# Attention-to-output-projection handover in a two-half sliding-window attention layer: longer spill with deferred fourth row block, lookahead limits, earlier allocation of the last weight column, and work moved to GpSimd

A Trainium2 kernel in Tile, reviewed for correctness before it was run.

## The reference

~~~python
import math
import jax, jax.numpy as jnp
from jax import lax
import numpy as np
D_MODEL = 2048
BATCH = 1
SEQ = 1024
DEPTH = 1
N_MIXERS = 3
HEAD_DIM = 64
N_HEADS = D_MODEL // HEAD_DIM
BRANCH = N_HEADS * HEAD_DIM
N_KV_A = N_HEADS // 8
KV_A = N_KV_A * HEAD_DIM
WINDOW = 128
BLOCK = 128
NORM_EPS = 1e-6
NEG = -1e30
A_COLS = BRANCH + 2 * KV_A + BRANCH
B_COLS = 4 * BRANCH
C_COLS = 4 * BRANCH + N_HEADS
kernel_name = "hybrid_swa_stickbreak_fox_trunk"
def _n_layers_of(kind):
    return sum(1 for i in range(DEPTH) if i % N_MIXERS == kind)
def _alibi_slopes(n):
    return jnp.asarray(2.0 ** (-8.0 * np.arange(1, n + 1, dtype=np.float32) / n), dtype=jnp.float32)
def rmsnorm(x, g):
    xf = x.astype(jnp.float32)
    r = lax.rsqrt(jnp.mean(xf * xf, axis=-1, keepdims=True) + NORM_EPS)
    return (xf * r * g.astype(jnp.float32)).astype(x.dtype)
def swa_sink_mixer(h, w_in, sinks):
    B, S, _ = h.shape
    nb = S // BLOCK
    G = N_HEADS // N_KV_A
    q, k, v, z = jnp.split(h @ w_in, [BRANCH, BRANCH + KV_A, BRANCH + 2 * KV_A], axis=-1)
    q = q.reshape(B, nb, BLOCK, N_KV_A, G, HEAD_DIM).astype(jnp.float32)
    k = k.reshape(B, nb, BLOCK, N_KV_A, HEAD_DIM).astype(jnp.float32)
    v = v.reshape(B, nb, BLOCK, N_KV_A, HEAD_DIM).astype(jnp.float32)
    def band(a):
        prev = jnp.concatenate([jnp.zeros_like(a[:, :1]), a[:, :-1]], axis=1)
        return jnp.concatenate([prev, a], axis=2)
    kb, vb = band(k), band(v)
    scores = jnp.einsum('bnqhgd,bnkhd->bnhgqk', q, kb) * (HEAD_DIM ** -0.5)
    qi = jnp.arange(BLOCK)[:, None]
    kj = jnp.arange(2 * BLOCK)[None, :]
    dist = (qi + BLOCK - kj).astype(jnp.float32)
    s_pos = jnp.arange(nb)[:, None, None] * BLOCK - BLOCK + kj[None]
    valid = (dist >= 0) & (dist < WINDOW) & (s_pos >= 0)
    slopes = _alibi_slopes(N_HEADS).reshape(N_KV_A, G)
    scores = scores - slopes[:, :, None, None] * dist
    scores = jnp.where(valid[None, :, None, None], scores, NEG)
    sink = sinks.astype(jnp.float32).reshape(N_KV_A, G)
    sink_col = jnp.broadcast_to(sink[None, None, :, :, None, None], scores.shape[:-1] + (1,))
    p = jax.nn.softmax(jnp.concatenate([scores, sink_col], axis=-1), axis=-1)[..., :-1]
    o = jnp.einsum('bnhgqk,bnkhd->bnqhgd', p, vb).reshape(B, S, BRANCH)
    return o, z
def stick_breaking_mixer(h, w_in):
    B, S, _ = h.shape
    nb = S // BLOCK
    q, k, v, z = jnp.split(h @ w_in, 4, axis=-1)
    q = q.reshape(B, nb, BLOCK, N_HEADS, HEAD_DIM).transpose(1, 0, 3, 2, 4).astype(jnp.float32)
    k = k.reshape(B, S, N_HEADS, HEAD_DIM).astype(jnp.float32)
    v = v.reshape(B, S, N_HEADS, HEAD_DIM).astype(jnp.float32)
    s_pos = jnp.arange(S)
    scale = HEAD_DIM ** -0.5
    def block(args):
        qb, n = args
        t_pos = n * BLOCK + jnp.arange(BLOCK)
        logits = jnp.einsum('bhqd,bshd->bhqs', qb, k) * scale
        before = s_pos[None, :] < t_pos[:, None]
        log_fail = jnp.where(before, jax.nn.log_sigmoid(-logits), 0.0)
        incl = lax.cumsum(log_fail, axis=3, reverse=True)
        suffix = jnp.concatenate([incl[..., 1:], jnp.zeros_like(incl[..., :1])], axis=-1)
        a = jnp.where(before, jnp.exp(jax.nn.log_sigmoid(logits) + suffix), 0.0)
        return jnp.einsum('bhqs,bshd->bqhd', a, v)
    o = lax.map(block, (q, jnp.arange(nb)))
    o = o.transpose(1, 0, 2, 3, 4).reshape(B, S, BRANCH)
    return o, z
def forgetting_mixer(h, w_in, b_f):
    B, S, _ = h.shape
    nb = S // BLOCK
    q, k, v, z, f_logit = jnp.split(h @ w_in, [BRANCH, 2 * BRANCH, 3 * BRANCH, 4 * BRANCH], axis=-1)
    log_f = jax.nn.log_sigmoid(f_logit.astype(jnp.float32) + b_f.astype(jnp.float32))
    cum = lax.cumsum(log_f, axis=1).transpose(0, 2, 1)
    q = q.reshape(B, nb, BLOCK, N_HEADS, HEAD_DIM).transpose(1, 0, 3, 2, 4).astype(jnp.float32)
    cq = cum.reshape(B, N_HEADS, nb, BLOCK).transpose(2, 0, 1, 3)
    k = k.reshape(B, S, N_HEADS, HEAD_DIM).astype(jnp.float32)
    v = v.reshape(B, S, N_HEADS, HEAD_DIM).astype(jnp.float32)
    s_pos = jnp.arange(S)
    scale = HEAD_DIM ** -0.5
    def block(args):
        qb, cqb, n = args
        t_pos = n * BLOCK + jnp.arange(BLOCK)
        logits = jnp.einsum('bhqd,bshd->bhqs', qb, k) * scale + cqb[..., :, None] - cum[:, :, None, :]
        causal = s_pos[None, :] <= t_pos[:, None]
        p = jax.nn.softmax(jnp.where(causal, logits, NEG), axis=-1)
        return jnp.einsum('bhqs,bshd->bqhd', p, v)
    o = lax.map(block, (q, cq, jnp.arange(nb)))
    o = o.transpose(1, 0, 2, 3, 4).reshape(B, S, BRANCH)
    return o, z
def setup_inputs(seed: int = 0) -> dict:
    key = jax.random.key(seed)
    ks = jax.random.split(key, 12)
    n_a, n_b, n_c = _n_layers_of(0), _n_layers_of(1), _n_layers_of(2)
    f32 = jnp.float32
    nrm = jax.random.normal
    return {
        "x": nrm(ks[0], (BATCH, SEQ, D_MODEL), f32),
        "g_pre": 1.0 + 0.02 * nrm(ks[1], (DEPTH, D_MODEL), f32),
        "g_post": 1.0 + 0.02 * nrm(ks[2], (DEPTH, D_MODEL), f32),
        "w_in_a": nrm(ks[3], (n_a, D_MODEL, A_COLS), f32) * D_MODEL ** -0.5,
        "w_out_a": nrm(ks[4], (n_a, BRANCH, D_MODEL), f32) * BRANCH ** -0.5,
        "sinks_a": 0.5 * nrm(ks[5], (n_a, N_HEADS), f32),
        "w_in_b": nrm(ks[6], (n_b, D_MODEL, B_COLS), f32) * D_MODEL ** -0.5,
        "w_out_b": nrm(ks[7], (n_b, BRANCH, D_MODEL), f32) * BRANCH ** -0.5,
        "w_in_c": nrm(ks[8], (n_c, D_MODEL, C_COLS), f32) * D_MODEL ** -0.5,
        "b_f_c": 1.0 + 5.0 * jax.random.uniform(ks[9], (n_c, N_HEADS), f32),
        "w_out_c": nrm(ks[10], (n_c, BRANCH, D_MODEL), f32) * BRANCH ** -0.5,
    }
def reference(x, g_pre, g_post, w_in_a, w_out_a, sinks_a, w_in_b, w_out_b, w_in_c, b_f_c, w_out_c):
    for i in range(DEPTH):
        kind, j = i % N_MIXERS, i // N_MIXERS
        h = rmsnorm(x, g_pre[i])
        if kind == 0:
            o, z = swa_sink_mixer(h, w_in_a[j], sinks_a[j])
            w_out = w_out_a[j]
        elif kind == 1:
            o, z = stick_breaking_mixer(h, w_in_b[j])
            w_out = w_out_b[j]
        else:
            o, z = forgetting_mixer(h, w_in_c[j], b_f_c[j])
            w_out = w_out_c[j]
        y = (o.astype(z.dtype) * jax.nn.silu(z)) @ w_out
        x = x + rmsnorm(y, g_post[i])
    return x
_drawn_inputs = setup_inputs
def setup_inputs(seed=0):
    import zlib
    import numpy as np
    out = dict(_drawn_inputs(seed))
    spreads = {}
    factors = {}
    for name, (base, spread) in spreads.items():
        noise = np.random.default_rng([zlib.crc32(name.encode()), seed]).standard_normal(out[name].shape)
        drawn = base * np.exp(spread * noise) if base else spread * noise
        out[name] = __import__('jax').numpy.asarray(drawn.astype(out[name].dtype))
    for name, factor in factors.items():
        out[name] = (out[name] * factor).astype(out[name].dtype)
    return out
~~~

## The kernel before

This version passed the check below.

~~~python
from contextlib import ExitStack
import numpy as np
import concourse.bass as bass
import concourse.tile as tile
from concourse import mybir
from concourse.masks import make_identity
from concourse._compat import with_exitstack
F32 = mybir.dt.float32
F32R = mybir.dt.float32r
BF16 = mybir.dt.bfloat16
I32 = mybir.dt.int32
U32 = mybir.dt.uint32
AF = mybir.ActivationFunctionType
ALU = mybir.AluOpType
AX = mybir.AxisListType
P = 128
D = 2048
SEQ = 1024
HALF = 512
NB = HALF // P
KC = D // P
NH = 32
HD = 64
NKV = 4
NPAIR = NH // 2
COL_K = D
COL_V = D + NKV * HD
COL_Z = D + 2 * NKV * HD
EPS = 1e-6
BIG = 1e30
QUAD = 4
NQUAD = NH // QUAD
QTR = P // QUAD
WIN = P + QTR
SLOPES = [float(s) for s in 2.0 ** (-8.0 * np.arange(1, QUAD + 1, dtype=np.float32) / NH)]
RAW_BUFS = 4
SPLIT_BUFS = 3
G_BUFS = 4
LOOK_SPLIT = 2
LOOK_W = 3
LO_BUFS = 6
LOOK_DMA = 5
WARM = 8
F_BUFS = 1
SQ_SLOT, FIN_SLOT, FIN_STEP = 12, 10, 7
W_BUFS = 3
PD_BUFS = 4
S_BUFS, O_BUFS = 3, 1
SPILL = 13
OUT_SLOT = 128 + SPILL
QSL, ZSL = ((4, 7), (8, 9)), (11, 15)
SSL, TSL, FSL, VSL = 8, 12, 16, (18, 15)
MOVES = "AADPAADPAADAAADP"
PRE_PARTS = (122, 124, 126)
PIN_FROM = 125
TSL_LAST, VSL_LAST = 14, ((18, 18, 18, 16), (18, 17, 16, 16))
@with_exitstack
def tile_swa_layer(
    ctx: ExitStack,
    tc: tile.TileContext,
    x: bass.AP,
    g_pre: bass.AP,
    g_post: bass.AP,
    w_in: bass.AP,
    w_out: bass.AP,
    sinks: bass.AP,
    out: bass.AP,
):
    nc = tc.nc
    xf = x.rearrange("b s d -> (b s) d")
    of = out.rearrange("b s d -> (b s) d")
    w1 = w_in.rearrange("o k c -> (o k) c")
    w2 = w_out.rearrange("o k c -> (o k) c")
    const = ctx.enter_context(tc.tile_pool(name="const", bufs=1))
    kvp = ctx.enter_context(tc.tile_pool(name="kvp", bufs=1))
    hp = ctx.enter_context(tc.tile_pool(name="hp", bufs=1))
    up = ctx.enter_context(tc.tile_pool(name="up", bufs=1))
    gp = ctx.enter_context(tc.tile_pool(name="gp", bufs=RAW_BUFS))
    sm = ctx.enter_context(tc.tile_pool(name="sm", bufs=4))
    dram = ctx.enter_context(tc.tile_pool(name="dram", bufs=1, space=bass.MemoryType.DRAM))
    ps = ctx.enter_context(tc.tile_pool(name="ps", bufs=2, space=bass.MemoryType.PSUM))
    ident = const.tile([P, P], F32, name="ident")
    make_identity(nc, ident)
    qrows = [slice(QTR * a, QTR * (a + 1)) for a in range(QUAD)]
    setup = tc.tile_pool(name="setup", bufs=1)
    stp = setup.__enter__()
    maskf = stp.tile([P, QTR], F32, name="maskf")
    nc.gpsimd.memset(maskf, 1.0)
    disti = stp.tile([P, P], I32, name="disti")
    for rows in qrows:
        nc.gpsimd.affine_select(
            out=maskf[rows], in_=maskf[rows], pattern=[[1, QTR]], compare_op=ALU.is_gt, fill=0.0, base=0,
            channel_multiplier=-1,
        )
        nc.gpsimd.iota(disti[rows], pattern=[[-1, P]], base=P - QTR, channel_multiplier=1)
    mask = const.tile([P, QTR], U32, name="mask")
    nc.vector.tensor_copy(mask, maskf)
    distb = const.tile([P, P], F32, name="distb")
    nc.vector.tensor_copy(distb, disti)
    nc.vector.scalar_tensor_tensor(
        distb[:, P - QTR :], maskf, float(P), distb[:, P - QTR :], op0=ALU.mult, op1=ALU.add
    )
    for a, rows in enumerate(qrows):
        nc.vector.tensor_scalar(distb[rows], distb[rows], SLOPES[a], None, op0=ALU.mult)
    setup.__exit__(None, None, None)
    big = const.tile([P, 1], F32, name="big")
    nc.vector.memset(big, BIG)
    mhalf = const.tile([P, 1], F32, name="mhalf")
    nc.vector.memset(mhalf, -0.5)
    sinks_all = const.tile([P, NQUAD, QUAD], F32, name="sinks_all")
    nsink = const.tile([P, NQUAD], F32, name="nsink")
    ssp = const.tile([P, 2, NB, 4], F32, name="ssp")
    r2 = const.tile([P, 2, NB], F32, name="r2")
    ssx = const.tile([P, NB, 4], F32, name="ssx")
    rcol = const.tile([P, NB], F32, name="rcol")
    rhalf = const.tile([P, NB], F32, name="rhalf")
    rrow = const.tile([P, HALF], F32, name="rrow")
    ssx1 = const.tile([P, NB, 4], F32, name="ssx1")
    rcol1 = const.tile([P, NB], F32, name="rcol1")
    gcol = const.tile([P, KC], F32, name="gcol")
    k_x = kvp.tile([P, NKV, 2, 5, P], F32R, tag="k", name="k_x")
    v_n = kvp.tile([P, 5, NKV, P], F32R, tag="vn", name="v_n")
    v_s = kvp.tile([P, NB, NKV, P], F32R, tag="vs", name="v_s")
    nc.gpsimd.memset(v_n[:, 0, :, :].bitcast(F32), 0.0)
    nc.gpsimd.memset(k_x[:, :, :, 0, :].bitcast(F32), 0.0)
    y_dram = dram.tile([HALF, D], F32, name="y_dram")
    def rsqrt(dst, ss, rest=EPS):
        n = dst.shape[1]
        v = sm.tile([P, n], F32, tag="rs_v", name="rs_v")
        nc.vector.tensor_scalar(v, ss, 1.0 / D, rest, op0=ALU.mult, op1=ALU.add)
        r0 = sm.tile([P, n], F32, tag="rs_r", name="rs_r")
        nc.gpsimd.tensor_tensor(r0, v, mhalf.broadcast_to([P, n]) if n > 1 else mhalf, op=ALU.pow)
        w = sm.tile([P, n], F32, tag="rs_w", name="rs_w")
        nc.vector.scalar_tensor_tensor(w, r0, -0.5, r0, op0=ALU.mult, op1=ALU.mult)
        nc.vector.tensor_tensor(w, w, v, op=ALU.mult)
        nc.vector.scalar_tensor_tensor(dst, w, 1.5, r0, op0=ALU.add, op1=ALU.mult)
    def src_in(col, g):
        return w1[g * 512 : (g + 1) * 512, col : col + P].rearrange("(k p) c -> p k c", p=P)
    def src_v(g):
        return w1[g * 256 : (g + 1) * 256, COL_V : COL_V + 256].rearrange("(k p) c -> p k c", p=P)
    def src_out(c, k):
        return w2[k * P : (k + 1) * P, c * 512 : (c + 1) * 512]
    stream = []
    for half in range(2):
        for g in range(8):
            stream.append((src_v(g), 2, "v", ("v", g)))
        for t in range(2):
            for g in range(4):
                stream.append((src_in(COL_K + t * P, g), 4, "k", ("k", t, g)))
        for p in range(0, NPAIR, 2):
            for col in (p * P, (p + 1) * P, COL_Z + p * P, COL_Z + (p + 1) * P):
                for g in range(4):
                    stream.append((src_in(col, g), 4, "in", ("in", col, g)))
        for c in range(3 if half else 4):
            for k in range(KC):
                stream.append((src_out(c, k), 1, "out", ("out", c, k)))
                if half and c and k % 2:
                    kl = 8 * (c - 1) + k // 2
                    stream.append((src_out(3, kl), 1, kl, ("out", 3, kl)))
    state = {"dma": 0, "split": 0, "use": 0, "part": 0, "take": 0, "pin": False}
    raws, splits = {}, {}
    wl = []
    kept = {}
    def lo_tile():
        return gp.tile([P, 512], F32R, tag="g_lo", name="g_lo", bufs=LO_BUFS)
    def pump_dma(limit):
        while state["dma"] < min(limit, len(stream)):
            i = state["dma"]
            src, nk, kind, key = stream[i]
            raw = gp.tile([P, 512], F32, tag="raw", name="raw")
            nc.sync.dma_start(raw.rearrange("p (k c) -> p k c", k=nk) if nk > 1 else raw, src)
            lo = None
            if key in kept:
                lo = wl[1][:, kind, :] if isinstance(kind, int) else lo_tile()
                nc.sync.dma_start(lo.bitcast(F32), kept[key])
            raws[i] = (raw, lo)
            state["dma"] += 1
    def pump_split(limit):
        while state["split"] < min(limit, len(stream)):
            i = state["split"]
            pump_dma(i + 1)
            raw, lo = raws.pop(i)
            kind, key = stream[i][2:]
            if isinstance(kind, int):
                hi = wl[0][:, kind, :]
            else:
                hi = gp.tile([P, 512], F32R, tag="g_hi", name="g_hi", bufs=G_BUFS)
            nc.scalar.copy(hi, raw)
            if lo is None:
                lo = lo_tile()
                nc.vector.tensor_tensor(lo, raw, hi.bitcast(F32), op=ALU.subtract)
                kept[key] = dram.tile([P, 512], F32, name=f"lo{i}")
                nc.sync.dma_start(kept[key], lo.bitcast(F32))
            splits[i] = (hi, lo)
            state["split"] += 1
    def next_granule(look_split=LOOK_W, look_dma=LOOK_DMA):
        while isinstance(stream[state["use"]][2], int):
            state["use"] += 1
        i = state["use"]
        state["use"] += 1
        pump_split(i + 1 + look_split)
        pump_dma(i + 1 + look_dma)
        return splits.pop(i)
    def x_src(half, c0, c1):
        return xf[half * HALF : (half + 1) * HALF, c0:c1].rearrange("(b p) c -> p b c", p=P)
    def x_transpose(xs, k, h):
        pt = ps.tile([P, NB, P], F32, tag="o" if k % 4 == 3 else "s", name="pt_x", bufs=O_BUFS if k % 4 == 3 else S_BUFS)
        for b in range(NB):
            nc.tensor.transpose(pt[:, b, :], xs[:, b, :], ident)
        pt = pt.rearrange("p b t -> p (b t)")
        nc.scalar.activation(h[0][:, k, :], pt, AF.Copy, scale=gcol[:, k : k + 1])
        nc.vector.scalar_tensor_tensor(
            h[1][:, k, :], pt, gcol[:, k : k + 1], h[0][:, k, :].bitcast(F32), op0=ALU.mult, op1=ALU.subtract
        )
    def x_square(xs, c, junks, pin):
        for b in range(NB):
            acc = ssx[:, b, c : c + 1]
            if b < 2:
                pin(nc.scalar.activation(junks[0], xs[:, b, :], AF.Square, accum_out=acc))
            else:
                pin(
                    nc.vector.tensor_tensor_reduce(
                        out=junks[1], in0=xs[:, b, :], in1=xs[:, b, :], scale=1.0, scalar=0.0,
                        op0=ALU.mult, op1=ALU.add, accum_out=acc,
                    )
                )
    def x_scales(ss, r):
        ms = sm.tile([P, NB], F32, tag="ms", name="ms")
        nc.vector.tensor_reduce(ms, ss, axis=AX.X, op=ALU.add)
        rsqrt(r, ms)
    def x_row(r, dst):
        pt = ps.tile([P, NB, P], F32, tag="o", name="pt_r", bufs=O_BUFS)
        for b in range(NB):
            nc.tensor.transpose(pt[:, b, :], r[:, b : b + 1].broadcast_to([P, P]), ident)
        nc.scalar.copy(dst, pt.rearrange("p b t -> p (b t)"))
    def broadcast_row(dst, row):
        nc.sync.dma_start(dst, row.broadcast_to([P, dst.shape[1]]))
    def v_evac(pv, b, half):
        src = pv.rearrange("p (k d) -> p k d", d=HD)
        r = 0.5 if half else rhalf[:, b : b + 1]
        vh = v_n[:, b + 1, :, 0:HD]
        nc.scalar.activation(vh, src, AF.Copy, scale=r)
        nc.vector.scalar_tensor_tensor(
            v_n[:, b + 1, :, HD:P], src, r, vh.bitcast(F32), op0=ALU.mult, op1=ALU.subtract
        )
        nc.gpsimd.tensor_copy(v_s[0:HD, b], v_n[HD:P, b].bitcast(F32))
        nc.gpsimd.tensor_copy(v_s[HD:P, b], v_n[0:HD, b + 1].bitcast(F32))
    def v_diff(pool, kv):
        y = pool.tile([P, 2, NB, P], F32R, tag="vy", name="v_y", bufs=1)
        d = pool.tile([P, NB, P], F32, tag="vd", name="v_d", bufs=1)
        nc.gpsimd.tensor_tensor(
            d, v_n[:, 0:NB, kv, :].bitcast(F32), v_n[:, 1 : NB + 1, kv, :].bitcast(F32), op=ALU.subtract
        )
        nc.gpsimd.tensor_tensor(d[:, :, 0:HD], d[:, :, 0:HD], d[:, :, HD:P], op=ALU.add)
        for i, rows in enumerate((slice(0, HD), slice(HD, P))):
            src = d[rows, :, 0:HD]
            yh, yl = y[rows, i, :, 0:HD], y[rows, i, :, HD:P]
            nc.gpsimd.tensor_copy(yh, src)
            nc.gpsimd.tensor_tensor(yl, src, yh.bitcast(F32), op=ALU.subtract)
            other = slice(HD, P) if i == 0 else slice(0, HD)
            nc.gpsimd.tensor_copy(y[other, i], y[rows, i].bitcast(F32))
        return y
    def k_evac(pk, t, half):
        k32 = pk
        if not half:
            k32 = gp.tile([P, 512], F32, tag="tmp", name="k32", bufs=1)
            nc.vector.tensor_tensor(k32, pk, rrow, op=ALU.mult)
        pk3 = k32.rearrange("p (b j) -> p b j", j=P)
        for i in range(2):
            kv = 2 * t + i
            src = pk3[i * HD : (i + 1) * HD]
            here, there = slice(i * HD, (i + 1) * HD), slice((1 - i) * HD, (2 - i) * HD)
            kh, kl = k_x[here, kv, 0, 1:5, :], k_x[here, kv, 1, 1:5, :]
            nc.scalar.copy(kh, src)
            nc.vector.tensor_copy(k_x[there, kv, 0, 1:5, :], kh.bitcast(F32))
            nc.vector.tensor_tensor(kl, src, kh.bitcast(F32), op=ALU.subtract)
            nc.vector.tensor_copy(k_x[there, kv, 1, 1:5, :], kl.bitcast(F32))
    def passes(gr, h):
        return ((gr[0], h[0]), (gr[1], h[0]), (gr[0], h[1]))
    def mm(*args, **kw):
        ins = nc.tensor.matmul(*args, **kw)
        if state["pin"]:
            tc.keep_in_program_order(ins)
    def in_slot(acc, h, g, fresh, done):
        gr = next_granule()
        for i in range(4):
            k = g * 4 + i
            for j, (w, hh) in enumerate(passes(gr, h)):
                mm(
                    acc,
                    lhsT=w[:, i * P : (i + 1) * P],
                    rhs=hh[:, k, :],
                    start=fresh and i == 0 and j == 0,
                    stop=done and i == 3 and j == 2,
                )
    def att_scores(a, half, b, s, e):
        i = a["quad"]
        kv = i // 2
        s_ps = ps.tile([P, 512], F32, tag="s", name="s_ps", bufs=S_BUFS)
        s3 = s_ps[:, 0 : 2 * WIN].rearrange("p (l c) -> p l c", c=WIN)
        if s == 0 and e == 0:
            a["t", b] = a["pool"].tile([P, 2, 2, P + 1], F32, tag="t", name="t", bufs=2)
            a["m", b] = sm.tile([P, 2, 2], F32, tag="m", name="m")
            a["den", b] = sm.tile([P, 2, 2], F32, tag="den", name="den")
            nc.gpsimd.tensor_copy(
                a["t", b][:, :, :, P : P + 1], nsink[:, i : i + 1].unsqueeze(2).unsqueeze(3).broadcast_to([P, 2, 2, 1])
            )
        t, m, den = a["t", b][:, s, e], a["m", b][:, s, e : e + 1], a["den", b][:, s, e : e + 1]
        q0 = (2 * s + e) * QTR
        mm(
            s3,
            lhsT=a["q", b // 2][:, 4 * (b % 2) + 2 * s + e, :, :].rearrange("p a i -> p (a i)"),
            rhs=k_x[:, kv].rearrange("p l b j -> p l (b j)")[:, :, b * P + q0 : b * P + q0 + WIN],
            start=True,
            stop=True,
        )
        if half == 0 and b == 0:
            if P - q0 > QTR:
                nc.vector.memset(s3[:, 0, QTR : P - q0], BIG)
            nc.vector.copy_predicated(s3[:, 0, P:], mask, big.broadcast_to([P, QTR]))
        else:
            nc.vector.copy_predicated(s3[:, :, P:], mask.unsqueeze(1).broadcast_to([P, 2, QTR]), s3[:, :, 0:QTR])
        nc.vector.scalar_tensor_tensor(t[:, 0:P], distb, 2.0 ** -i, s3[:, 1, QTR:], op0=ALU.mult, op1=ALU.add)
        nc.vector.tensor_tensor_reduce(
            out=t[:, 0:P],
            in0=s3[:, 0, QTR:],
            in1=t[:, 0:P],
            scale=1.0,
            scalar=nsink[:, i : i + 1],
            op0=ALU.add,
            op1=ALU.min,
            accum_out=m,
        )
        nc.scalar.activation(t, t, AF.Exp, bias=m, scale=-1.0, accum_out=den)
    def att_transpose(a, half, b, fast):
        pool = a["pool"]
        t, den = a.pop(("t", b)), a.pop(("den", b))
        rec = sm.tile([P, 2, 2], F32, tag="rec", name="rec")
        nc.vector.reciprocal(rec, den)
        wb = 2 if half else W_BUFS
        w = pool.tile([P, QUAD, 2, 2, QTR], F32, tag="w", name="w", bufs=wb)
        for e, dst, src, n in ((0, 0, QTR, 3), (0, 3, 0, 1), (1, 0, 0, 4)):
            if half:
                nc.vector.tensor_tensor(
                    w[:, dst : dst + n, :, e, :].rearrange("p g s i -> p s g i"),
                    t[:, :, e, src : src + n * QTR].rearrange("p s (g i) -> p s g i", i=QTR),
                    rec[:, :, e : e + 1].unsqueeze(3).broadcast_to([P, 2, n, QTR]),
                    op=ALU.mult,
                )
                continue
            for s in range(2):
                nc.scalar.activation(
                    w[:, dst : dst + n, s, e, :],
                    t[:, s, e, src : src + n * QTR].rearrange("p (g i) -> p g i", i=QTR),
                    AF.Copy, scale=rec[:, s, e : e + 1],
                )
        wt = pool.tile([P, QUAD, P], F32, tag="w", name="wt", bufs=wb)
        nc.vector.transpose(wt.rearrange("p g c -> p (g c)"), w.rearrange("p g s e i -> p (g s e i)"))
        x = pool.tile([P, QUAD, P], F32, tag="w", name="px", bufs=wb)
        if fast:
            for n in range(QUAD * QUAD):
                k, c = divmod(n, QUAD)
                copy = {"A": nc.scalar.copy, "P": nc.gpsimd.tensor_copy, "D": nc.vector.tensor_copy}[MOVES[n]]
                copy(x[qrows[3 - k], c, :], wt[qrows[c], 3 - k, :])
        else:
            pd = dram.tile([P, QUAD * P], F32, tag="pd", name="pd", bufs=PD_BUFS)
            nc.sync.dma_start(pd, wt.rearrange("p g c -> p (g c)"))
            src = pd.rearrange("(c i) (k j) -> k i c j", i=QTR, j=P)
            for k in range(QUAD):
                nc.sync.dma_start(x[qrows[k]], src[k])
        a["x", b] = x
        if fast:
            att_parts(a, half, b, lambda ins: ins)
    def att_parts(a, half, b, pin):
        pool = a["pool"]
        x = a.pop(("x", b))
        f = pool.tile([P, 2, QUAD, P], F32R, tag="f", name="f", bufs=F_BUFS)
        g = pool.tile([P, QUAD, P], F32R, tag="g", name="g", bufs=1)
        pin(nc.scalar.copy(f[:, 0], x))
        pin(nc.vector.tensor_tensor(f[:, 1], x, f[:, 0].bitcast(F32), op=ALU.subtract))
        first = half == 0 and b == 0
        for l, dst in () if first else ((0, slice(HD, P)), (1, slice(0, HD))):
            nc.gpsimd.affine_select(
                out=g[dst].rearrange("p a (s i) -> p (a s) i", i=HD),
                in_=f[HD:P, l].rearrange("p a (s i) -> p (a s) i", i=HD).bitcast(F32),
                pattern=[[0, 2 * QUAD], [-1, HD]], compare_op=ALU.is_gt, fill=0.0, base=0, channel_multiplier=1,
            )
        a["f", b] = (f, g)
    def att_values(a, half, b):
        i = a["quad"]
        kv = i // 2
        pool = a["pool"]
        f, g = a.pop(("f", b))
        y = a["y"]
        o_ps = ps.tile([P, 4, 2, HD], F32, tag="o", name="o_ps", bufs=O_BUFS)
        flat = o_ps.rearrange("p a h i -> p (a h i)")
        for s in range(2):
            v = v_n[:, b + 1, kv, :] if s else v_s[:, b, kv, :]
            cols = slice(s * HD, (s + 1) * HD)
            terms = ((v, f[:, 0, :, cols]), (v, f[:, 1, :, cols]), (y[:, s, b, :], g[:, :, cols]))
            if half == 0 and b == 0:
                terms = terms[:2]
            for j, (lhsT, rhs) in enumerate(terms):
                ins = nc.tensor.matmul(
                    flat[:, s * 256 : (s + 1) * 256].rearrange("p (a i) -> p a i", i=HD), lhsT=lhsT, rhs=rhs,
                    start=s == 0 and j == 0, stop=j + 1 == len(terms), skip_group_check=True,
                )
                if s or j or state["pin"]:
                    tc.keep_in_program_order(ins)
        oc = pool.tile([P, 4, HD], F32, tag="oc", name="oc", bufs=1)
        s = pool.tile([P, 2, 2, HD], F32, tag="sb", name="s_o", bufs=1)
        s4 = s.rearrange("p s e i -> p (s e) i")
        nc.scalar.copy(oc[0:HD], o_ps[HD:P, :, 0, :])
        nc.scalar.copy(oc[HD:P], o_ps[0:HD, :, 1, :])
        nc.vector.tensor_tensor(s4[0:HD], o_ps[0:HD, :, 0, :], oc[0:HD], op=ALU.add)
        nc.vector.tensor_tensor(s4[HD:P], o_ps[HD:P, :, 1, :], oc[HD:P], op=ALU.add)
        sl = slice(b * P, (b + 1) * P)
        for e in range(2):
            nc.vector.tensor_tensor(
                a["u"][:, 2 * i + e, sl].rearrange("p (s i) -> p s i", i=HD),
                s[:, :, e, :],
                a["z", e][:, sl].rearrange("p (s i) -> p s i", i=HD),
                op=ALU.mult,
            )
    events = {}
    def at(slot, fn):
        events.setdefault(slot, []).append(fn)
    def run_events(slot):
        for fn in events.pop(slot, []):
            fn()
    def q_evac(a, half, e, acc, part):
        if e == 0:
            a["q", part] = a["pool"].tile([P, 2 * NB, QUAD, QTR], F32R, tag=f"q{part}", name="q", bufs=1)
        n = HALF // 2
        cols = slice(part * n, (part + 1) * n)
        scale = 1.0
        if half:
            src, scale = acc[:, cols], -0.125
        else:
            src = gp.tile([P, HALF], F32, tag="tmp", name="q32", bufs=1)[:, 0:n]
            nc.vector.scalar_tensor_tensor(src, acc[:, cols], -0.125, rrow[:, cols], op0=ALU.mult, op1=ALU.mult)
        src = src.rearrange("p (t i) -> p t i", i=QTR)
        low, high = slice(0, HD), slice(HD, P)
        for hh, here, there in ((0, low, high), (1, high, low)):
            qh = a["q", part][here, :, 2 * e + hh, :]
            lo = a["q", part][there, :, 2 * e + hh, :]
            if half:
                nc.scalar.mul(qh, src[here], scale)
                nc.vector.scalar_tensor_tensor(
                    lo, src[here], scale, qh.bitcast(F32), op0=ALU.mult, op1=ALU.subtract
                )
            else:
                nc.scalar.copy(qh, src[here])
                nc.vector.tensor_tensor(lo, src[here], qh.bitcast(F32), op=ALU.subtract)
    def z_evac(a, half, e, acc):
        z = a["pool"].tile([P, HALF], F32, tag="z", name="z", bufs=3)
        th = gp.tile([P, HALF], F32, tag="tmp", name="th", bufs=1)
        src = acc
        if not half:
            nc.vector.tensor_tensor(z, acc, rrow, op=ALU.mult)
            src = z
        nc.scalar.activation(th, src, AF.Tanh, scale=0.5)
        nc.vector.scalar_tensor_tensor(z, th, 1.0, src, op0=ALU.add, op1=ALU.mult)
        a["z", e] = z
    def in_phase(half, h, u, pool):
        for n, slot in enumerate(PRE_PARTS):
            at(slot, lambda n=n: pump_parts(state["take"] + n + 1))
        y = None
        for i in range(NQUAD):
            s0 = 16 * i
            a = {"pool": pool, "quad": i, "u": u}
            accs = []
            if i % 2 == 0:
                y = {}
                at(s0 + VSL[half] - 3, lambda y=y, kv=i // 2: y.update(t=v_diff(pool, kv)))
            for part, slots in enumerate(QSL):
                for e, slot in enumerate(slots):
                    at(s0 + slot, lambda a=a, e=e, part=part, accs=accs: q_evac(a, half, e, accs[e], part))
            for e, slot in enumerate(ZSL):
                at(s0 + slot, lambda a=a, e=e, accs=accs: z_evac(a, half, e, accs[2 + e]))
            last = i == NQUAD - 1
            for b in range(NB):
                sb = s0 + 4 * b
                for s in range(2):
                    for e in range(2):
                        at(sb + SSL + 2 * s + e, lambda a=a, b=b, s=s, e=e: att_scores(a, half, b, s, e))
                at(sb + (TSL_LAST if last else TSL), lambda a=a, b=b, last=last: att_transpose(a, half, b, half or last))
                if not (half or last):
                    at(sb + FSL, lambda a=a, b=b: att_parts(a, half, b, tc.keep_in_program_order))
                at(
                    sb + (VSL_LAST[half][b] if last else VSL[half]),
                    lambda a=a, b=b, y=y: (a.update(y=y["t"]), att_values(a, half, b)),
                )
            for j in range(4):
                accs.append(ps.tile([P, HALF], F32, tag="acc", name="acc_i", bufs=4))
                for g in range(4):
                    state["pin"] = s0 + 4 * j + g >= PIN_FROM
                    in_slot(accs[j], h, g, g == 0, g == 3)
                    run_events(s0 + 4 * j + g)
    parts, pieces = [], {}
    def pump_parts(limit):
        while state["part"] < min(limit, len(parts)):
            i = state["part"]
            src, cols = parts[i]()
            hi = gp.tile([P, 512], F32R, tag="u_hi", name="u_hi", bufs=SPLIT_BUFS)
            lo = gp.tile([P, 512], F32R, tag="u_lo", name="u_lo", bufs=SPLIT_BUFS)
            hi_v, lo_v = (x.rearrange("p (k t) -> p k t", t=cols) if cols < 512 else x for x in (hi, lo))
            nc.scalar.copy(hi_v, src)
            nc.vector.tensor_tensor(lo_v, src, hi_v.bitcast(F32), op=ALU.subtract)
            pieces[i] = (hi, lo)
            state["part"] += 1
    def next_part():
        i = state["take"]
        state["take"] += 1
        pump_parts(i + 1 + LOOK_SPLIT)
        return pieces.pop(i)
    def out_slot(accs, k, fresh, done):
        gr = next_granule()
        u = next_part()
        for b in range(NB):
            for j, (w, uu) in enumerate(passes(gr, u)):
                mm(
                    accs[b],
                    lhsT=uu[:, b * P : (b + 1) * P],
                    rhs=w,
                    start=fresh and j == 0,
                    stop=done and j == 2,
                )
    def y_evac(acc, half, b, c, yg, gpost, junk):
        nc.scalar.activation(junk, acc, AF.Square, accum_out=ssp[:, half, b, c : c + 1])
        nc.vector.tensor_tensor(yg, acc, gpost, op=ALU.mult)
    def y_scale(half, b):
        ss = sm.tile([P, 1], F32, tag="ss", name="ss")
        nc.vector.tensor_reduce(ss, ssp[:, half, b, :], axis=AX.X, op=ALU.add)
        rsqrt(r2[:, half, b : b + 1], ss)
    def finalize(pool, b, c):
        rows, cols = slice(b * P, (b + 1) * P), slice(c * 512, (c + 1) * 512)
        yt = pool.tile([P, 512], F32, tag="xt1", name="fin_y", bufs=2)
        xt = pool.tile([P, 512], F32, tag="xt1", name="fin_x", bufs=2)
        nc.sync.dma_start(yt, y_dram[rows, cols])
        nc.sync.dma_start(xt, xf[rows, cols])
        def finish():
            tc.keep_in_program_order(
                nc.vector.scalar_tensor_tensor(yt, yt, r2[:, 0, b : b + 1], xt, op0=ALU.mult, op1=ALU.add)
            )
            nc.sync.dma_start(of[rows, cols], yt)
        return finish
    def v_accs():
        return [ps.tile([P, 2, 256], F32, tag="acc", name="acc_v", bufs=4) for _ in range(2)]
    def v_slot(pvs, h, k, gr):
        i = k % 2
        for b in range(NB):
            for j, (w, hh) in enumerate(passes(gr, h)):
                mm = nc.tensor.matmul(
                    pvs[b // 2][:, b % 2, :],
                    lhsT=hh[:, k, b * P : (b + 1) * P],
                    rhs=w[:, i * 256 : (i + 1) * 256],
                    start=k == 0 and j == 0 and b % 2 == 0,
                    stop=k == KC - 1 and j == 2,
                    skip_group_check=True,
                )
                if k == 0 and b % 2:
                    tc.keep_in_program_order(mm)
    h_hi = hp.tile([P, KC, HALF], F32R, tag="hh", name="h_hi0")
    h_lo = hp.tile([P, KC, HALF], F32R, tag="hl", name="h_lo0")
    h0 = (h_hi, h_lo)
    xall = up.tile([P, NB, D], F32, tag="u", name="xall")
    def x_cols(k0, k1):
        nc.sync.dma_start(xall[:, :, k0 * P : k1 * P], x_src(0, k0 * P, k1 * P))
    with tc.tile_pool(name="pro", bufs=1) as pro:
        junks = [pro.tile([P, 512], BF16, name=f"junk{i}") for i in range(2)]
        grow = gp.tile([P, 512], F32, tag="tmp", name="grow", bufs=1)[0:KC, 0:P]
        gps = ps.tile([P, KC], F32, tag="s", name="gps", bufs=S_BUFS)
        x_cols(0, 1)
        nc.sync.dma_start(grow, g_pre.rearrange("o (k p) -> (o k) p", p=P))
        pump_dma(1)
        x_cols(1, 2)
        warm = ps.tile([P, NB, P], F32, tag="o", name="warm", bufs=O_BUFS)
        for i in range(WARM):
            nc.tensor.transpose(warm[:, i % NB, :], ident, ident)
        nc.tensor.transpose(gps, grow, ident[:KC, :KC])
        nc.vector.tensor_copy(gcol, gps)
        x_cols(2, 4)
        pump_dma(2)
        x_cols(4, 6)
        pump_split(1)
        pump_dma(3)
        pvs = v_accs()
        def x_piece(k):
            x_transpose(xall[:, :, k * P : (k + 1) * P], k, h0)
        x_piece(0)
        x_piece(1)
        x_cols(6, 8)
        nc.sync.dma_start(sinks_all.rearrange("p q a -> p (q a)"), sinks.broadcast_to([P, NH]))
        for a, rows in enumerate(qrows):
            nc.gpsimd.tensor_scalar(nsink[rows], sinks_all[rows, :, a], -1.0, None, op0=ALU.mult)
        for k in range(KC):
            if k % 2 == 0:
                gr = next_granule(1, 3)
                if k + 8 < KC:
                    x_cols(k + 8, k + 10)
            v_slot(pvs, h0, k, gr)
            if k + 2 < KC:
                x_piece(k + 2)
            if k == KC - 3:
                for c in range(3):
                    x_square(xall[:, :, c * 512 : (c + 1) * 512], c, junks, tc.keep_in_program_order)
            if k == KC - 1:
                x_square(xall[:, :, 3 * 512 :], 3, junks, tc.keep_in_program_order)
        x_scales(ssx, rcol)
        nc.vector.tensor_scalar(rhalf, rcol, 0.5, None, op0=ALU.mult)
        for b in range(NB):
            v_evac(pvs[b // 2][:, b % 2, :], b, 0)
    def k_phase(h, half):
        for t in range(2):
            acc = ps.tile([P, HALF], F32, tag="acc", name="acc_k", bufs=4)
            for g in range(4):
                in_slot(acc, h, g, g == 0, g == 3)
                if t == 0 and g == 0 and not half:
                    x_row(rcol, rrow)
            k_evac(acc, t, half)
    k_phase(h0, 0)
    def new_u(n):
        u = up.tile([P, KC, HALF], F32, tag="u", name=f"u{n}")
        return u
    def out_accs(c):
        if c % 2 == 0:
            return [ps.tile([P, 512], F32, tag="acc", name="acc_o", bufs=4) for _ in range(NB)]
        tags = (("s", S_BUFS),) * S_BUFS + (("o", O_BUFS),) * O_BUFS
        return [ps.tile([P, 512], F32, tag=t, name="acc_s", bufs=n) for t, n in tags]
    u0 = new_u(0)
    parts += [lambda k=k: (u0[:, k, :], 512) for c in range(4) for k in range(KC)]
    rrow1 = const.tile([P, HALF], F32, name="rrow1")
    with tc.tile_pool(name="att0", bufs=1) as att:
        def sq_load(b, c):
            xp = gp.tile([P, 512], F32, tag="raw", name="xp")
            nc.sync.dma_start(xp, xf[HALF + b * P : HALF + (b + 1) * P, c * 512 : (c + 1) * 512])
            at(SQ_SLOT + 6 * (4 * b + c) + 4, lambda: sq_make(xp, b, c))
        def sq_make(xp, b, c):
            xjunk = att.tile([P, 512], BF16, tag="oc", name="xjunk", bufs=1)
            tc.keep_in_program_order(nc.scalar.activation(xjunk, xp, AF.Square, accum_out=ssx1[:, b, c : c + 1]))
        for b in range(NB):
            for c in range(4):
                at(SQ_SLOT + 6 * (4 * b + c), lambda b=b, c=c: sq_load(b, c))
        at(SQ_SLOT + 6 * 16 + 4, lambda: x_scales(ssx1, rcol1))
        in_phase(0, h0, u0, att)
        accs = out_accs(0)
        for k in range(SPILL):
            run_events(128 + k)
            out_slot(accs, k, k == 0, False)
        state["pin"] = False
    h1 = (
        hp.tile([P, KC, HALF], F32R, tag="hh", name="h_hi1"),
        hp.tile([P, KC, HALF], F32R, tag="hl", name="h_lo1"),
    )
    with tc.tile_pool(name="out0", bufs=1) as op:
        junks = [op.tile([P, 512], BF16, name=f"junk1{i}") for i in range(2)]
        xts = {}
        x_row(rcol1, rrow1)
        def chunk_load(k):
            xb = op.tile([P, HALF], F32, tag="xb", name="xb", bufs=4)
            for a in range(4):
                d0 = k * P + 32 * a
                nc.sync.dma_start(
                    xb[32 * a : 32 * a + 32, :].rearrange("j (c i) -> j c i", i=32),
                    xf[HALF:SEQ, d0 : d0 + 32].rearrange("(c j) i -> j c i", j=32),
                )
            xts["b", k] = xb
        def chunk_split(k):
            xt = op.tile([P, HALF], F32, tag="xtr", name="xtr", bufs=2)
            tc.keep_in_program_order(nc.vector.transpose(xt, xts.pop(("b", k))))
            nc.vector.tensor_tensor(xt, xt, rrow1, op=ALU.mult)
            nc.scalar.activation(h1[0][:, k, :], xt, AF.Copy, scale=gcol[:, k : k + 1])
            nc.vector.scalar_tensor_tensor(
                h1[1][:, k, :], xt, gcol[:, k : k + 1], h1[0][:, k, :].bitcast(F32), op0=ALU.mult, op1=ALU.subtract
            )
        for k in range(KC):
            at(OUT_SLOT + max(3 * k - 3, 0), lambda k=k: chunk_load(k))
            at(OUT_SLOT + 3 + 3 * k, lambda k=k: chunk_split(k))
        for c in range(4):
            if c:
                accs = out_accs(c)
            gpo = op.tile([P, 512], F32, tag="gpo", name="gpo", bufs=1)
            broadcast_row(gpo, g_post[:, c * 512 : (c + 1) * 512])
            for k in range(SPILL if c == 0 else 0, KC):
                out_slot(accs, k, k == 0, k == KC - 1)
                run_events(128 + 16 * c + k)
            for b in range(NB):
                yg = op.tile([P, 512], F32, tag="yg", name="yg", bufs=2)
                y_evac(accs[b], 0, b, c, yg, gpo, junks[0])
                nc.sync.dma_start(y_dram[b * P : (b + 1) * P, c * 512 : (c + 1) * 512], yg)
    assert not events, sorted(events)
    pvs = v_accs()
    for k in range(KC):
        if k % 2 == 0:
            gr = next_granule()
        v_slot(pvs, h1, k, gr)
        if k == 3:
            nc.gpsimd.tensor_copy(k_x[:, :, :, 0, :], k_x[:, :, :, 4, :].bitcast(F32))
            nc.gpsimd.tensor_copy(v_n[:, 0], v_n[:, 4].bitcast(F32))
    for b in range(NB):
        v_evac(pvs[b // 2][:, b % 2, :], b, 1)
    k_phase(h1, 1)
    u1 = new_u(1)
    parts += [lambda k=k: (u1[:, k, :], 512) for c in range(3) for k in range(KC)]
    parts += [lambda b=b, j=j: (u1[:, 4 * j : 4 * j + 4, b * P : (b + 1) * P], P) for b in range(NB) for j in range(4)]
    with tc.tile_pool(name="att1", bufs=1) as att:
        fins = {}
        def fin_start(b, c):
            fins[(b, c)] = finalize(att, b, c)
        for b in range(NB):
            at(2 * b, lambda b=b: y_scale(0, b))
            for c in range(4):
                s0 = FIN_SLOT + FIN_STEP * (4 * b + c)
                at(s0, lambda b=b, c=c: fin_start(b, c))
                at(s0 + 4, lambda b=b, c=c: fins.pop((b, c))())
        in_phase(1, h1, u1, att)
        accs = out_accs(0)
        for k in range(SPILL):
            run_events(128 + k)
            out_slot(accs, k, k == 0, False)
        state["pin"] = False
    assert not events, sorted(events)
    y01 = kvp.tile([P, 2, D], F32, tag="k", name="y01")
    yts = [y01[:, 0], y01[:, 1]] + [kvp.tile([P, D], F32, tag=t, name="y23") for t in ("vn", "vs")]
    wl += (
        hp.tile([P, KC, 512], F32R, tag="hh", name="wl_hi"),
        hp.tile([P, KC, 512], F32R, tag="hl", name="wl_lo"),
    )
    with tc.tile_pool(name="out1", bufs=1) as op:
        junk = op.tile([P, 512], BF16, name="junk2")
        for c in range(3):
            if c:
                accs = out_accs(c)
            gpo = op.tile([P, 512], F32, tag="gpo", name="gpo1", bufs=2)
            broadcast_row(gpo, g_post[:, c * 512 : (c + 1) * 512])
            for k in range(SPILL if c == 0 else 0, KC):
                out_slot(accs, k, k == 0, k == KC - 1)
                run_events(128 + 16 * c + k)
            for b in range(NB):
                y_evac(accs[b], 1, b, c, yts[b][:, c * 512 : (c + 1) * 512], gpo, junk)
        pump_split(len(stream))
        assert not events, sorted(events)
        gpo = op.tile([P, 512], F32, tag="gpo", name="gpo1", bufs=2)
        broadcast_row(gpo, g_post[:, 3 * 512 : 4 * 512])
        part = op.tile([P, NB], F32, name="part")
        nc.vector.tensor_reduce(part, ssp[:, 1, :, 0:3], axis=AX.X, op=ALU.add)
        nc.vector.tensor_scalar(part, part, 1.0 / D, EPS, op0=ALU.mult, op1=ALU.add)
        for b in range(NB):
            blk = NB + b
            acc = ps.tile([P, 512], F32, tag="acc", name="acc_l", bufs=4)
            xt = []
            for c in range(4):
                xt.append(op.tile([P, 512], F32, tag="xt1", name="xt1", bufs=4))
                nc.sync.dma_start(xt[c], xf[blk * P : (blk + 1) * P, c * 512 : (c + 1) * 512])
            for k in range(KC):
                i = k % 4
                if i == 0:
                    u = next_part()
                for j, (w, uu) in enumerate(passes(wl, u)):
                    nc.tensor.matmul(
                        acc,
                        lhsT=uu[:, i * P : (i + 1) * P],
                        rhs=w[:, k, :],
                        start=k == 0 and j == 0,
                        stop=k == KC - 1 and j == 2,
                    )
            nc.scalar.activation(junk, acc, AF.Square, accum_out=ssp[:, 1, b, 3:4])
            rsqrt(r2[:, 1, b : b + 1], ssp[:, 1, b, 3:4], part[:, b : b + 1])
            nc.vector.tensor_tensor(yts[b][:, 3 * 512 :], acc, gpo, op=ALU.mult)
            for c in range(4):
                sl = slice(c * 512, (c + 1) * 512)
                nc.vector.scalar_tensor_tensor(
                    yts[b][:, sl], yts[b][:, sl], r2[:, 1, b : b + 1], xt[c],
                    op0=ALU.mult, op1=ALU.add,
                )
                nc.sync.dma_start(of[blk * P : (blk + 1) * P, sl], yts[b][:, sl])
_INS = ["x", "g_pre", "g_post", "w_in_a", "w_out_a", "sinks_a"]
def kernel(**inputs):
    import concourse.bacc as bacc
    from concourse.bass_utils import run_bass_kernel_spmd
    nc = bacc.Bacc("TRN2", target_bir_lowering=False, num_devices=1, dynamic_dma_scratch_size=1024)
    arrays, args = {}, []
    for name in _INS:
        a = np.ascontiguousarray(inputs[name])
        arrays[f"in_{name}"] = a
        args.append(nc.dram_tensor(f"in_{name}", a.shape, mybir.dt.from_np(a.dtype), kind="ExternalInput").ap())
    args.append(nc.dram_tensor("out_0", (1, SEQ, D), F32, kind="ExternalOutput").ap())
    with tile.TileContext(nc, schedule_with_timeline_sim=True) as tc:
        tile_swa_layer(tc, *args)
    r = run_bass_kernel_spmd(nc, [arrays], core_ids=[0])
    return r.results[0]["out_0"]
~~~

## The change

The change tightens the seam between the attention phase and the output projection. The spill grows to fourteen slots, and the first two slots run three row blocks each before the fourth block catches up, so the PE does not stall on the last `acc` bank. Lookahead is trimmed so that granules and `u` pieces still fit their buffers and no piece of `u` is split before its heads exist. Some first-half query residuals and transpose block moves go to GpSimd, and `wl` is allocated earlier because the longer spill prefetches into it.

~~~diff
--- before.py
+++ after.py
@@ -45,16 +45,16 @@
 SQ_SLOT, FIN_SLOT, FIN_STEP = 12, 10, 7
 W_BUFS = 3
 PD_BUFS = 4
 S_BUFS, O_BUFS = 3, 1
-SPILL = 13
+SPILL = 14
 OUT_SLOT = 128 + SPILL
 QSL, ZSL = ((4, 7), (8, 9)), (11, 15)
 SSL, TSL, FSL, VSL = 8, 12, 16, (18, 15)
-MOVES = "AADPAADPAADAAADP"
+MOVES = "AADPAADPAPDAPADP"
 PRE_PARTS = (122, 124, 126)
 PIN_FROM = 125
-TSL_LAST, VSL_LAST = 14, ((18, 18, 18, 16), (18, 17, 16, 16))
+TSL_LAST, VSL_LAST = 14, ((18, 18, 18, 17), (18, 17, 16, 16))
 @with_exitstack
 def tile_swa_layer(
     ctx: ExitStack,
     tc: tile.TileContext,
@@ -450,9 +450,9 @@
                     lo, src[here], scale, qh.bitcast(F32), op0=ALU.mult, op1=ALU.subtract
                 )
             else:
                 nc.scalar.copy(qh, src[here])
-                nc.vector.tensor_tensor(lo, src[here], qh.bitcast(F32), op=ALU.subtract)
+                nc.gpsimd.tensor_tensor(lo, src[here], qh.bitcast(F32), op=ALU.subtract)
     def z_evac(a, half, e, acc):
         z = a["pool"].tile([P, HALF], F32, tag="z", name="z", bufs=3)
         th = gp.tile([P, HALF], F32, tag="tmp", name="th", bufs=1)
         src = acc
@@ -508,25 +508,37 @@
             nc.scalar.copy(hi_v, src)
             nc.vector.tensor_tensor(lo_v, src, hi_v.bitcast(F32), op=ALU.subtract)
             pieces[i] = (hi, lo)
             state["part"] += 1
-    def next_part():
+    def next_part(look=LOOK_SPLIT):
         i = state["take"]
         state["take"] += 1
-        pump_parts(i + 1 + LOOK_SPLIT)
+        pump_parts(i + 1 + look)
         return pieces.pop(i)
-    def out_slot(accs, k, fresh, done):
-        gr = next_granule()
-        u = next_part()
-        for b in range(NB):
+    def out_mms(accs, blocks, gr, u, fresh, done):
+        for b in blocks:
             for j, (w, uu) in enumerate(passes(gr, u)):
                 mm(
                     accs[b],
                     lhsT=uu[:, b * P : (b + 1) * P],
                     rhs=w,
                     start=fresh and j == 0,
                     stop=done and j == 2,
                 )
+    def out_slot(accs, k, fresh, done, look=LOOK_SPLIT):
+        out_mms(accs, range(NB), next_granule(), next_part(look), fresh, done)
+    def spill(accs):
+        run_events(128)
+        first = next_granule(LOOK_W - 1), next_part(1)
+        out_mms(accs, range(3), *first, True, False)
+        run_events(129)
+        second = next_granule(LOOK_W - 1), next_part(1)
+        out_mms(accs, range(3), *second, False, False)
+        out_mms(accs, (3,), *first, True, False)
+        out_mms(accs, (3,), *second, False, False)
+        for k in range(2, SPILL):
+            run_events(128 + k)
+            out_slot(accs, k, False, False, min(LOOK_SPLIT, 13 - k) if k < SPILL - 1 else LOOK_SPLIT)
     def y_evac(acc, half, b, c, yg, gpost, junk):
         nc.scalar.activation(junk, acc, AF.Square, accum_out=ssp[:, half, b, c : c + 1])
         nc.vector.tensor_tensor(yg, acc, gpost, op=ALU.mult)
     def y_scale(half, b):
@@ -644,11 +656,9 @@
                 at(SQ_SLOT + 6 * (4 * b + c), lambda b=b, c=c: sq_load(b, c))
         at(SQ_SLOT + 6 * 16 + 4, lambda: x_scales(ssx1, rcol1))
         in_phase(0, h0, u0, att)
         accs = out_accs(0)
-        for k in range(SPILL):
-            run_events(128 + k)
-            out_slot(accs, k, k == 0, False)
+        spill(accs)
         state["pin"] = False
     h1 = (
         hp.tile([P, KC, HALF], F32R, tag="hh", name="h_hi1"),
         hp.tile([P, KC, HALF], F32R, tag="hl", name="h_lo1"),
@@ -714,20 +724,18 @@
                 s0 = FIN_SLOT + FIN_STEP * (4 * b + c)
                 at(s0, lambda b=b, c=c: fin_start(b, c))
                 at(s0 + 4, lambda b=b, c=c: fins.pop((b, c))())
         in_phase(1, h1, u1, att)
+        wl += (
+            hp.tile([P, KC, 512], F32R, tag="hh", name="wl_hi"),
+            hp.tile([P, KC, 512], F32R, tag="hl", name="wl_lo"),
+        )
         accs = out_accs(0)
-        for k in range(SPILL):
-            run_events(128 + k)
-            out_slot(accs, k, k == 0, False)
+        spill(accs)
         state["pin"] = False
     assert not events, sorted(events)
     y01 = kvp.tile([P, 2, D], F32, tag="k", name="y01")
     yts = [y01[:, 0], y01[:, 1]] + [kvp.tile([P, D], F32, tag=t, name="y23") for t in ("vn", "vs")]
-    wl += (
-        hp.tile([P, KC, 512], F32R, tag="hh", name="wl_hi"),
-        hp.tile([P, KC, 512], F32R, tag="hl", name="wl_lo"),
-    )
     with tc.tile_pool(name="out1", bufs=1) as op:
         junk = op.tile([P, 512], BF16, name="junk2")
         for c in range(3):
             if c:
~~~

## The check

The check is the build for the chip, then a run in the instruction-level simulator with its race detector on. The run must end, and the outputs must be finite and agree with the reference within bounds. The ways it can end:

A. it passes
B. a data race: two accesses to the same memory (SBUF, PSUM or DRAM) that nothing orders, a PSUM bank conflict among them
C. a semaphore race: a wait that different increments can meet, or an increment or clear that is not ordered with a wait and can change what the wait sees
D. deadlock or hang: instructions wait on each other for ever, whether the build finds the cycle, the simulator stops, or the run times out
E. NaN or inf turns up in an output or on the way
F. wrong values: finite, but they differ from the reference by more than the check allows
G. a read of memory that was never written or still holds another tile's data, or an access out of bounds
H. the build refuses the kernel: no space, an operand or instruction that the hardware rules do not allow, or a check of the builder such as low-precision accumulation
I. the chip stops the program with an error

## The review, before the run

**Order of `u` writes and splits.** Pieces 14 and 15 read `u[:, 14]` and `u[:, 15]`, which the last quad writes. In half 0 its block 3 runs at 112+12+17 = 141. In half 1 it runs at 112+12+16 = 140.
- `spill` runs events 128 to 141, so both are reached.
- For k = 2..12 the piece limit is k+1+min(2, 13-k), which is at most 14, so only pieces up to 13 are split.
- Pieces 12 and 13 belong to quad 6, finished by slot 126.
- At k = 13 `run_events(141)` comes first. Then `LOOK_SPLIT` raises the limit to 16 and splits 14 and 15.
- Half 1 has the same offsets with `take` starting at 64, since 14+2+48 = 64 pieces were used.

**`u_hi`/`u_lo`, three slots.** `PRE_PARTS` splits pieces 0..2. `next_part(1)` twice gives limits 2 and 3, so nothing new is split while `first` is held. Piece 3 is requested at k = 2, after block 3 has used both held pieces.

**`g_hi`, four slots.** Let the first spill granule be n. The in-phase has split to n+2. `next_granule(LOOK_W - 1)` adds nothing for `first` and n+3 for `second`, so n..n+3 fill four slots. At k = 2, n+4 and n+5 take slots whose readers are all earlier in the code.

**`g_lo`, six slots: the least trusted place.** `look_dma` stays 5. In half 1 the `second` call prefetches n+6 while n..n+5 are live and n is still needed by `out_mms(accs, (3,), *first, True, False)`. That is seven tiles for six slots.
- The load of n+6 must wait for block 3's matmuls.
- Those matmuls need only granules n and n+1, already loaded, two pieces of `u`, plus `acc` banks freed by `q_evac` and `z_evac`. None of them needs n+6.
- There is no cycle, only a late prefetch, provided the scheduler goes past the blocked DMA.
- In half 0 `lo` is made at split time, so only n..n+3 are live.

**PSUM.** Each block has its own `acc` bank. `start` is set once per block: `first` for blocks 0..2, then `first` for block 3, each followed by `second` with `fresh` false. First writes stay in order 0, 1, 2, 3. Block 3's bank waits for the last `z_evac` at slot 127, which precedes it and depends on no later PE work. The pinned order follows the code.

**`wl`.** At k = 13 `pump_dma` reaches n+18, the first integer-kind entry (c = 1: k = 0, k = 1, then kl = 0). It indexes `wl[1]`, so the earlier `wl +=` is required and present. Every read of `h1` is traced before that write, the last of them in `in_phase(1, ...)`, so the shared `hh`/`hl` slots are released by earlier matmuls.

**Events.** `OUT_SLOT` becomes 142, and the out loop's first `run_events` is 142. The last `chunk_split` is at 142+3+45 = 190, and the loop ends at 191. Within slot 138, block 2's values were registered before block 3's transpose, so the single `f` and `g` slots alternate correctly.

**GpSimd residual.** `nc.gpsimd.tensor_tensor(lo, src[here], ...)` sits only in the `else` branch, where `src` is the SBUF `tmp` tile. No PSUM operand reaches GpSimd, which the Trainium skill's "PSUM — Partial Sum Buffer" page forbids.
- Output partitions differ from input partitions. GpSimd copies in `v_evac` already cross halves, and `v_diff` already writes an F32R difference there. The combination in one two-input instruction is new, which leaves a small build risk.
- Shapes agree at [64, 8, 32]. The subtraction is the same fp32 operation.
- The single `tmp` slot is freed only after the ACT and GpSimd readers.

**`MOVES`.** It still has 16 letters, and the new P entries copy SBUF to SBUF in fp32.

**Python.** `spill`, `out_mms` and the tuple unpacking match their signatures. `out_mms` uses the pinning `mm`.

Chances: A 83%, B 2%, C 1%, D 6%, E 1%, F 2%, G 1%, H 4%, I 0%.

Forecast: A

## The result

The version passed the check. It also gave the right result on a Trainium2 chip.

## An earlier try

An earlier version of this change read memory that it had not written, or went out of bounds:

~~~text
RuntimeError: Attempt to read data for sbuf tensor u0_794 (id: 98) accessed memory that's potentially conflicting with
  - xall_130 (line 579, id: 29)
~~~

From that version to this one:

~~~diff
--- before.py
+++ after.py
@@ -524,8 +524,8 @@
                     start=fresh and j == 0,
                     stop=done and j == 2,
                 )
-    def out_slot(accs, k, fresh, done):
-        out_mms(accs, range(NB), next_granule(), next_part(), fresh, done)
+    def out_slot(accs, k, fresh, done, look=LOOK_SPLIT):
+        out_mms(accs, range(NB), next_granule(), next_part(look), fresh, done)
     def spill(accs):
         run_events(128)
         first = next_granule(LOOK_W - 1), next_part(1)
@@ -537,7 +537,7 @@
         out_mms(accs, (3,), *second, False, False)
         for k in range(2, SPILL):
             run_events(128 + k)
-            out_slot(accs, k, False, False)
+            out_slot(accs, k, False, False, min(LOOK_SPLIT, 13 - k) if k < SPILL - 1 else LOOK_SPLIT)
     def y_evac(acc, half, b, c, yg, gpost, junk):
         nc.scalar.activation(junk, acc, AF.Square, accum_out=ssp[:, half, b, c : c + 1])
         nc.vector.tensor_tensor(yg, acc, gpost, op=ALU.mult)
~~~

## Which parts matter

Each of these was run through the same check:

- the change without its part at lines 49 to 49 (from `SPILL = 13`) of the kernel before: was refused by the build ("AssertionError: assertion failed: !self.released /   line 697, in tile_swa_layer: run_events(128 + 16 * c + k) /   line 430, in run_events: fn()")
- the change without its part at lines 53 to 56 (from `MOVES = "AADPAADPAADAAADP"`) of the kernel before: passed the check

## Why

**The lookahead into `u`.** This is the place that broke in the earlier try, and the fix lies in one expression.
- The last quad is quad 7, so s0 = 112. It writes rows 14 and 15 of `u`. With `VSL_LAST` 17, block 3 of half 0 runs `att_values` in event 112 + 12 + 17 = 141.
- The earlier try called `next_part()` with `LOOK_SPLIT` 2 in the spill loop. At k = 12 the limit was 12 + 1 + 2 = 15, so piece 14 was split right after event 140.
- Piece 14 reads the whole row `u0[:, 14, :]`, and its columns 384 to 511 were still unwritten. `u0` takes the one `"u"` slot after `xall`, so the message names `u0_794` and `xall_130`.
- Now `min(LOOK_SPLIT, 13 - k)` gives 1 at k = 12 and a limit of 14, so the last piece split is 13. At k = 13 `run_events(141)` comes first, and only then does the limit rise to 16.
- Half 1 runs the same block in event 140. By the code, the earlier try's k = 12 was safe there.

The three-line difference between the two tries is that cap and its parameter, so it decides the point.

**`SPILL` and event 141.** `att_values` allocates `oc` and `sb` from the attention pool, which closes after `spill(accs)`. With `SPILL` 14 the loop ends with `run_events(141)`, inside the pool. With `SPILL` 13 the run was refused with `!self.released`, from `run_events(128 + 16 * c + k)`. Event 141 had moved to the out loop, after the pool closed. The inner frame of that assertion is not printed, so the exact line in `att_values` is not settled.

**Slot 17 and `MOVES`.** Putting the old lines 53 to 56 back also passed. So neither the new letters nor the later slot is needed for a right result. With 16, block 3 of half 0 falls in event 140.

**Two granules held for block 3.** `second` is fetched while `first` is still needed by `out_mms(accs, (3,), *first, True, False)`.
- `g_hi`: `LOOK_W - 1` makes the splits end at n+3, where n is the first spill granule. That fills four slots exactly.
- `g_lo` in half 1: the load of n+6 stands earlier in the code, and block 3's matmuls, which still hold n's slot, stand later. The load waits for the matmuls. They need granules n and n+1, two pieces, and the bank that `z_evac` frees at slot 127. None of these waits for n+6, so no cycle closes.

**`wl`.** In half 1 the stream's first integer kind is 18 entries after the first spill granule. At k = 13 `pump_dma` reaches it and indexes `wl[1]`. Left at its old place, `wl` would still be an empty list there (not run). `h1`'s readers all stand earlier, the last of them in `in_phase`.

**PSUM.** Each row block has its own `acc` bank. `fresh` is true once per block, with `first` in both cases. A second `True` would have thrown away the first partial sum (not run).

**GpSimd subtraction.** In the `else` branch `src` is the SBUF `tmp` tile, so no PSUM operand reaches GpSimd.

**Not settled.** No run drops the `g_hi` limit, the `wl` move or the GpSimd change alone. No run shows whether the change saves time.

## On a chip

The chip gave the right result, which supports the new GpSimd subtraction with its output on other partitions than its inputs, as far as a right result can. The Trainium skill's "GPSIMD Engine Reference" warns that consecutive Pool instructions do not order the eight cores; by the code, the inputs come from VectorE and ScalarE and the result goes to TensorE, so no such pair arises in this step. Nothing shown says how the new order affects time on the chip.

## The review in hindsight

The forecast was right. The step that decided it was: "For k = 2..12 the piece limit is k+1+min(2, 13-k), which is at most 14, so only pieces up to 13 are split." Set against block 3's event at 141, this is the comparison that the earlier try got wrong at k = 12.

The review also saw that the load of n+6 in `g_lo` needs a seventh tile, and it closed that by listing what block 3's matmuls need. It left a condition, "provided the scheduler goes past the blocked DMA", which the pass now answers for this build.

One point open to question is the ranking. The review named `g_lo` as least trusted, where the shortage of slots, since no cycle closes, costs only a wait. The piece lookahead has a margin of zero at k = 12 in half 0: one more piece is a read of another tile's bytes. It also did not say that event 141 must fall inside `spill` because the attention pool closes after it. The run with `SPILL` 13 shows that tie.

## What to carry to other kernels

When a producer is moved to a later slot or a loop is lengthened, recompute for every trip the furthest item that the lookahead touches, and compare it with the slot in which that item is fully written. One trip too early was enough here for a read of bytes that still belonged to an earlier tile. When deferred events allocate from a scoped pool, check that the last event still runs before the pool closes, because slot numbers and loop lengths are then tied.
